# A change to a kernel

A Trainium2 kernel in raw Bass. Each change is traced through the code before it is run; then its result is given, and at the end why.

## The inputs

From the reference program:

~~~python
D_MODEL = 1024
BATCH = 1
SEQ = 256
DEPTH = 1
HEAD_DIM = 64
BLK = 128
NEG_INF = -1e30
SWA_WINDOW = 128
A_Q_HEADS = 4
A_KV_HEADS = 2
A_GROUP = A_Q_HEADS // A_KV_HEADS
A_COLS = (A_Q_HEADS + 2 * A_KV_HEADS) * HEAD_DIM
DILATED_PAIRS = ((128, 1), (512, 4), (2048, 16))
B_N_GROUPS = len(DILATED_PAIRS)
B_HEADS_PER_GROUP = 4
B_HEADS = B_N_GROUPS * B_HEADS_PER_GROUP
B_COLS = 3 * B_HEADS * HEAD_DIM
SEQ_ALIGN = BLK * max(d for _, d in DILATED_PAIRS)
C_HEADS = 8
C_NOPE = 64
C_ROPE = 32
C_V = 64
Q_LORA = 256
KV_LORA = 128
ROPE_THETA = 10000.0
C_COLS = Q_LORA + KV_LORA + C_ROPE
N_IN = A_COLS + B_COLS + C_COLS
D_MIX = A_Q_HEADS * HEAD_DIM + B_HEADS_PER_GROUP * HEAD_DIM + C_HEADS * C_V
N_BUCKETS = 32
MAX_DISTANCE = 2048
N_BIAS_HEADS = A_Q_HEADS + B_HEADS
N_GROUPS = 4
EXPERTS_PER_GROUP = 8
N_EXPERTS = N_GROUPS * EXPERTS_PER_GROUP
TOP_K = 2
D_EXPERT = 256
ROW_BLK = 256
DEEPNORM_ALPHA = (2 * DEPTH) ** 0.25
DEEPNORM_BETA = (8 * DEPTH) ** -0.25
def setup_inputs(seed=0):
    out = dict(first_inputs(seed))
    for name, value in second_inputs(seed + 1).items():
        if name != "x":
            out[name + "_2"] = value
    return out
def setup_inputs(seed=0):
    import zlib
    import numpy as np
    out = dict(_drawn_inputs(seed))
    spreads = {}
    factors = {'sinks': 7.357,
     'rel_bias': 2.99,
     'mla_q_norm': 4.641,
     'b_route_group': 4.45,
     'gqa_q_norm_2': 8.0,
     'gqa_k_norm_2': 8.0,
     'mem_norm_2': 8.0,
     'diff_lambda_2': 2.882,
     'diff_subln_2': 8.0,
     'b_route_expert': 2.982}
    for name, (base, spread) in spreads.items():
        noise = np.random.default_rng([zlib.crc32(name.encode()), seed]).standard_normal(out[name].shape)
        drawn = base * np.exp(spread * noise) if base else spread * noise
        out[name] = __import__('jax').numpy.asarray(drawn.astype(out[name].dtype))
    for name, factor in factors.items():
        out[name] = (out[name] * factor).astype(out[name].dtype)
    return out
~~~

## The kernel

This version passes the check below. Parts that the changes do not touch are left out, as marked.

~~~python
import math
from contextlib import ExitStack
import numpy as np
import concourse.bass as bass
from concourse import mybir
F32 = mybir.dt.float32
BF16 = mybir.dt.bfloat16
F32R = mybir.dt.float32r
I32 = mybir.dt.int32
ALU = mybir.AluOpType
ACT = mybir.ActivationFunctionType
X = mybir.AxisListType.X
P = 128
T = 256
D = 1024
KC = D // P
COLS = 256
SLOT = KC * COLS
RING = 12
NEG = -1.0e30
LOW = -3.0e38
HD = 64
# ... lines 23 to 29 left out
BIAS_HEADS = A_HEADS + B_HEADS * B_GROUPS
VALS = 3 * P - 1
GROUPS, PER_GROUP = 4, 8
EXPERTS = GROUPS * PER_GROUP
# ... lines 34 to 36 left out
AT_ONCE = 4
PLACES = P // AT_ONCE
BUNCHES = EXPERTS // AT_ONCE
ROUNDS = T // PLACES
ABSENT = -1024.0
# ... lines 42 to 45 left out
GATE_TILES = (9, 10, 11, 17, 18, 19, 22, 23)
# ... lines 47 to 128 left out
PIECES = {f"bunch{b}_{k}": 2 for b in range(BUNCHES) for k in range(GATE_UP)}
def slot_of(n):
    if n < FIRST_EXPERT:
        return n % MIXERS_RING
    return EXPERT_SLOTS[n - FIRST_EXPERT] if n < FIRST2 else (n - FIRST2) % MIXERS_RING
def bunch_item(b, j):
# ... lines 135 to 141 stand in the diff
    jobs = [("xt", k) for k in range(4)] + [("bias",), ("cnat", 0), ("cnat", 1), ("vec",)]
    jobs += [("tile1", n) for n in range(4)]
    jobs += [("ct",), ("tile1", 4), ("ckt",), ("avn",), ("cq", 0, 0), ("cq", 0, 1), ("cq", 1, 0), ("cq", 1, 1)]
    jobs += [("tile1", 5)] + [("ck", k) for k in range(4)] + [("cv", 0), ("cv", 1)]
    jobs += [("tile1", 10)] + [("cqt", k) for k in range(4)] + [("tile1", 11)]
    turns.append((jobs, None))
# ... lines 148 to 152 left out
    for n, s in enumerate(steps):
        turns.append((fill[n:n + 1], s))
    for h in range(B_HEADS):
# ... lines 156 to 162 stand in the diff
        turned = [[("xt2", l, tt, half) for half in range(2)] for tt in range(2)]
        if l == 0:
            jobs = [("mk", l, 0), ("mk", l, 1), ("mv", l, 0)] + turned[0] + turned[1] + [("mv", l, 1)]
        else:
            jobs = turned[0] + [("mk", l, 0)] + turned[1] + [("mk", l, 1)]
        for n in range(6):
            jobs.append(("tile2", l, n))
# ... lines 170 to 175 left out
        before, behind = ([[] for _ in range(len(steps) + 2)] for _ in range(2))
# ... lines 177 to 195 left out
JOBS = [job for jobs, _ in TURNS for job in jobs]
JOB = {job: n for n, job in enumerate(JOBS)}
BY_DVE = [job[0] in TAKEN_BY_DVE for job in JOBS]
def taken(n):
    return sum(BY_DVE[m] == BY_DVE[n] for m in range(n + 1))
# ... lines 201 to 212 left out
    for n, (kind, l, h) in enumerate(STEPS):
# ... lines 214 to 227 left out
    kind = job[0]
# ... lines 229 to 237 left out
    if kind in ("mk", "mv"):
# ... lines 239 to 250 left out
OF_TILES, OF_ITEMS = ("tile1", "tile2"), ("bv", "y1", "y2")
SPLITS = []
# ... lines 253 to 264 left out
    before = [UNIT_OWNER[u - UNITS] for u, owner in enumerate(UNIT_OWNER) if owner == split and u >= UNITS]
# ... lines 266 to 288 left out
MIX_PARTS = [[(4, 8), (0, 3), (3, 4)]] + [[(0, 7), (7, 8)]] * LAYERS
# ... lines 290 to 293 left out
def build(nc, ins, out):
    ctx = ExitStack()
    with ctx:
        def sb(name, shape, dt=F32):
            return ctx.enter_context(nc.sbuf_tensor(name, shape, dt))
        def sem(name):
            return ctx.enter_context(nc.semaphore(name))
# ... lines 301 to 317 left out
        bias = sb("bias", [P, BIAS_HEADS * T])
        probs = sb("probs", [P, 2 * 1152])
# ... lines 320 to 327 left out
        router = router_w[:, :].rearrange("p (k n) -> p k n", k=KC)
        flags = sb("flags", [P, 2 * (ROUNDS - 1) * BUNCHES + 2], I32)
        psum = ctx.enter_context(nc.psum_tensor("psum", [P, 8, 512], F32))
        def bank(n):
            return psum[:, n, :]
        def c_(name):
            a, b = CONST[name]
            return const[:, a:b]
        ident, swap, headsum, before = c_("ident"), c_("swap"), c_("headsum"), c_("before")
        slots = ring[:, :].rearrange("p (s k n) -> p s k n", s=RING, k=KC)
        x2 = x_nat[:, :].rearrange("p (t d) -> p t d", t=2)
        x4 = x_nat[:, :].rearrange("p (t k q) -> p t k q", t=2, k=KC)
        xT3 = xT[:, :].rearrange("p (k t) -> p k t", k=KC)
        y_nat = tiles[:, 0:2048].rearrange("p (t d) -> p t d", t=2)
        xT_1 = k_c[:, :].rearrange("p (k t) -> p k t", k=KC)
        mix3 = mixT[:, :].rearrange("p (k t) -> p k t", k=KC)
        a_high3, x_low3, mix_low3 = (a[:, :].rearrange("p (k t) -> p k t", k=KC) for a in (a_high, x_low, mix_low))
        def split_of(n):
            wide = P if SPLITS[n][0] in OF_TILES else COLS
# ... lines 347 to 380 left out
        places4 = tiles[:, 0:256].rearrange("p (t e s) -> p t e s", t=2, e=AT_ONCE)
        places2 = tiles[:, 0:256].rearrange("p (t s) -> p t s", t=2)
        weighed4 = tiles[:, 256:512].rearrange("p (t e s) -> p t e s", t=2, e=AT_ONCE)
# ... lines 384 to 398 left out
        x4 = x_nat[:, :].rearrange("p (t k q) -> p t k q", t=2, k=KC)
        used = [0]
        def col(n, rows_=P):
            a = used[0]
            used[0] += n
            assert used[0] <= 256
# ... lines 405 to 411 stand in the diff
        mem_sq, mem_rs = col(2), col(2)
        x_sq, x_rs = col(2), col(2)
        y_sq, y_ms, y_rs = col(8), col(2), col(2)
        lam_s, lam_e, neg_lam = col(4), col(4), col(2)
        lam_p = v_nat[:, 1024:1280]
        sub_g = col(2)
# ... lines 418 to 431 left out
        def rcol(n):
            a = rt[0]
# ... lines 434 to 440 stand in the diff
        e_mx1, e_mx2, e_t, e_x, w_1, w_2 = rcol(2), rcol(2), rcol(2), rcol(2), rcol(2), rcol(2)
        chosen, gates, rank = rcol(64), rcol(64), rcol(64)
        cnt_b, more_f, scan = rcol(BUNCHES), rcol(56), rcol(56)
        any_more = rcol(1)
        ones = rcol(P)
        rank3 = rank.rearrange("p (t e) -> p t e", t=2)
        gates3 = gates.rearrange("p (t e) -> p t e", t=2)
        chosen3 = chosen.rearrange("p (t e) -> p t e", t=2)
# ... lines 449 to 451 left out
        loaded = [sem(f"loaded{s}") for s in range(EXPERT_RING)]
        x_in, const_in, vec_in, small_in = sem("x_in"), sem("const_in"), sem("vec_in"), sem("small_in")
        const_rest_in = sem("const_rest_in")
        ln1_in, ln2_in, post_in = sem("ln1_in"), sem("ln2_in"), sem("post_in")
        table_in, bias_out, bias_in, mem_in = sem("table_in"), sem("bias_out"), sem("bias_in"), sem("mem_in")
        bias_b_in = sem("bias_b_in")
        p_ready = sem("p_ready")
        p_act, p_dve = sem("p_act"), sem("p_dve")
        setup = sem("setup")
        c_sums, c_rstd, c_scaled = sem("c_sums"), sem("c_rstd"), sem("c_scaled")
        qc_roped, kc_roped = sem("qc_roped"), sem("kc_roped")
        scores, maxed, exped = sem("scores"), sem("maxed"), sem("exped")
        normed, turned, turned_out = sem("normed"), sem("turned"), sem("turned_out")
        o_ready, o_out = sem("o_ready"), sem("o_out")
        mem_sum, mem_scaled = sem("mem_sum"), sem("mem_scaled")
        mem_turned, memT_out = sem("mem_turned"), sem("memT_out")
# ... lines 468 to 473 stand in the diff
        gu_ready, gate_exped, hidden_done = sem("gu_ready"), sem("gate_exped"), sem("hidden_done")
        hT_ready, hT_out = sem("hT_ready"), sem("hT_out")
        y_ready, y0_out, y1_out, summed = sem("y_ready"), sem("y0_out"), sem("y1_out"), sem("summed")
        more_in, more_down_in, more_used = sem("more_in"), sem("more_down_in"), sem("more_used")
        moe_done = sem("moe_done")
        x_scaled = sem("x_scaled")
        y_sum, y_rstd, x_done = sem("y_sum"), sem("y_rstd"), sem("x_done")
        lam_sum, lam_exp = sem("lam_sum"), sem("lam_exp")
        sigmoid = sem("sigmoid")
        roped, squared, gate_silu, gated = sem("roped"), sem("squared"), sem("gate_silu"), sem("gated")
        o_squared, sub_done, k_copied = sem("o_squared"), sem("sub_done"), sem("k_copied")
        router_in, latent_in = sem("router_in"), sem("latent_in")
        highs, lows = sem("highs"), sem("lows")
        x_highs, x_lows, mix_highs, mix_lows = sem("x_highs"), sem("x_lows"), sem("mix_highs"), sem("mix_lows")
        act_chain, dve_chain, moe_chain = sem("act_chain"), sem("dve_chain"), sem("moe_chain")
        stored = sem("stored")
        def rope_nth(l, n):
            order = [j[2] for j in JOBS if j[0] == "swap" and j[1] == l]
            return l * len(order) + order.index(n) + 1
        def silu_nth(l, n):
            order = [j[2] for j in JOBS if j[0] == "tile2" and j[1] == l and j[2] in GATE_TILES]
            return l * len(order) + order.index(n) + 1
        def hsq_nth(l, n):
            order = [j[2] for j in JOBS if j[0] == "hsq" and j[1] == l]
# ... lines 498 to 500 left out
        def _(sp):
# ... lines 502 to 531 left out
            def used_up(n):
                if n in LAST_SPLIT:
                    sp.wait_ge(lows, LAST_SPLIT[n] + 1)
                else:
                    sp.wait_ge(p_ready, LAST_JOB[ITEMS[n]] + 1)
# ... lines 537 to 543 left out
            def free_for_experts(n):
# ... lines 545 to 550 left out
                elif k < RING - 1:
                    owners = {UNIT_OWNER[u] for u in range(units_before(OPENING[1])) if u % UNITS // 2 == (k - 5) % 3}
                    sp.wait_ge(p_ready, max(max(users(n)) for n in owners) + 1)
# ... lines 554 to 558 left out
                    sp.wait_ge(maxed, STEP[("B", 0, B_HEADS - 1)] + 1)
                elif k == PROBS_T:
                    sp.wait_ge(o_ready, LAST_OUT_1)
# ... lines 562 to 568 stand in the diff
                free_for_experts(n)
                b, j = divmod(n - FIRST_EXPERT, PER_BUNCH)
                e = b * AT_ONCE + j % AT_ONCE
                to = expert_slot(n)
                if j < GATE_UP:
                    half = j // AT_ONCE
# ... lines 575 to 581 left out
            sp.dma_start(ident, ins["const_table"][:, 0:P]).then_inc(const_in, 16)
            sp.dma_start(x2, ins["x"][0].rearrange("(t p) d -> p t d", p=P)).then_inc(x_in, 16)
            for n in range(FIRST_EXPERT):
# ... lines 585 to 587 left out
                if n == 2:
                    sp.dma_start(const[:, P:N_CONST], ins["const_table"][:, P:N_CONST]).then_inc(const_rest_in, 16)
                    sp.wait_ge(p_dve, taken(JOB[("bias",)]))
                    sp.dma_start(bias_dram, bias_sb).then_inc(bias_out, 16)
                if n == 3:
                    sp.dma_start(w_uq, ins["w_uq"][0].rearrange("(k p) n -> p k n", p=P)).then_inc(latent_in, 16)
                    sp.dma_start(w_ukv, ins["w_ukv"][0]).then_inc(latent_in, 16)
# ... lines 595 to 601 left out
            with sp.If(some):
                with sp.Fori(0, ROUNDS - 1) as r:
                    with sp.Fori(0, BUNCHES) as g:
                        flag = sp.value_load(flags[0:1, bass.ds(r * BUNCHES + g, 1)], min_val=0, max_val=1)
                        with sp.If(flag):
                            n = sp.value_load(flags[0:1, bass.ds(r * BUNCHES + g + 56, 1)], min_val=0, max_val=55)
                            sp.wait_ge(y_ready, n * 2 + 2 * BUNCHES)
# ... lines 609 to 631 left out
        def _(pool):
            def small_loads():
                def vec(at, n, src):
                    pool.dma_start(vec_rows[at:at + n, 0:src.shape[1]], src).then_inc(vec_in, 16)
                vec(0, 16, ins["pre_norm_2"].rearrange("l (k q) -> (l k) q", q=P))
                vec(16, 16, ins["mem_norm_2"].rearrange("l (k q) -> (l k) q", q=P))
                vec(32, 2, ins["mla_q_norm"].rearrange("l (k q) -> (l k) q", q=P))
                vec(34, 1, ins["mla_kv_norm"])
                for at, name in ((35, "diff_subln_2"), (37, "gqa_q_norm_2"), (39, "gqa_k_norm_2")):
# ... lines 641 to 649 stand in the diff
            pool.dma_start(router[:, :, 0:GROUPS],
                           ins["w_route_group"][0].rearrange("(k p) n -> p k n", p=P)).then_inc(router_in, 16)
            for g in range(GROUPS):
                pool.dma_start(router[:, :, GROUPS + PER_GROUP * g:GROUPS + PER_GROUP * (g + 1)],
                               ins["w_route_expert"][0, g].rearrange("(k p) n -> p k n", p=P)).then_inc(router_in, 16)
            pool.wait_ge(bias_out, 16)
            pool.wait_ge(p_ready, JOB[("cv", 1)] + 1)
            pool.dma_start(bias3[:, A_HEADS:BIAS_HEADS, :], shifted_rows(A_HEADS, BIAS_HEADS - A_HEADS)
                           ).then_inc(bias_b_in, 16)
            for n, name in enumerate(("ln1_g", "ln1_b")):
                pool.dma_start(ln_row[:, n, :], ins[name][0].partition_broadcast(P)).then_inc(ln1_in, 16)
            pool.wait_ge(gu_half, 1)
            pool.dma_start(mem_nat, ins["mem_2"][0].rearrange("(t p) d -> p t d", p=P)).then_inc(mem_in, 16)
            pool.wait_ge(gu_ready, 1 + FIRST_SLOTS.index(LN_ROWS) // PER_BUNCH)
            for n, name in enumerate(("ln2_g", "ln2_b")):
                pool.dma_start(ln_row[:, n, :], ins[name][0].partition_broadcast(P)).then_inc(ln2_in, 16)
            pool.wait_ge(p_ready, JOB[("mv", 0, 1)] + 1)
# ... lines 667 to 670 left out
        def _(pe):
# ... lines 672 to 686 left out
            def natural_product(dst, job, low, order, waits):
# ... lines 688 to 696 left out
            def output_product(dst, job, phase):
                order = [k for a, b in MIX_PARTS[phase] for k in range(a, b)]
                waits = {a: mix_part(phase, n) for n, (a, b) in enumerate(MIX_PARTS[phase])}
                return natural_product(dst, job, mix_low3, order, waits if job[-2:] == (0, 0) else {})
            def from_act(job):
                pe.wait_ge(p_act, taken(JOB[job]))
            def from_dve(job):
                pe.wait_ge(p_dve, taken(JOB[job]))
# ... lines 705 to 710 left out
            def turn4(dst, src4, k):
                for c in range(2):
                    for tt in range(2):
                        mm = pe.transpose(dst[:, c * T + tt * P:c * T + tt * P + P], src4[:, tt, 2 * k + c, :], ident)
                return mm
            def run(job, j):
                kind = job[0]
                dst = bank(6 + j % 2)
                if j >= 2:
                    if BY_DVE[j - 2]:
                        pe.wait_ge(p_dve, taken(j - 2))
                    else:
                        pe.wait_ge(p_act, taken(j - 2))
# ... lines 724 to 734 left out
                elif kind == "bias":
                    pe.wait_ge(table_in, 48)
                    pe.wait_ge(setup, 1)
# ... lines 738 to 798 left out
                                       start=(k == 0), stop=(k == KC - 1))
                elif kind == "mv":
# ... lines 801 to 828 stand in the diff
                    for c in range(4):
                        mm = pe.matmul(dst[:, P * c:P * c + P], x4[:, tt, 4 * half + c, :],
# ... lines 831 to 851 left out
                mm.then_inc(p_ready, 1)
# ... lines 853 to 860 left out
            def run_scores(step):
# ... lines 862 to 871 left out
                elif kind == "C":
                    from_act(("cqt", 3))
                    pe.wait_ge(setup, 2)
# ... lines 875 to 995 left out
            def gather_half(half):
                dst = bank(4 + half)
                for c in range(4):
                    k = 4 * half + c
                    for tt in range(2):
                        mm = pe.matmul(dst[:, P * c:P * c + P],
                                       x2[:, tt, :].rearrange("p (q k) -> p k q", k=KC)[:, k, :],
                                       places2[:, tt, :], start=(tt == 0), stop=(tt == 1))
                mm.then_inc(gathered_ready, 1)
# ... lines 1005 to 1048 left out
            def turn_memory(k):
                pe.wait_ge(mem_scaled, 2)
                turn4(bank(4), mem4, k).then_inc(mem_turned, 1)
            def more_bunch(n):
                i = n + BUNCHES
                pe.wait_ge(placed, i + 1)
                gather()
                pe.wait_ge(gathered_out, 2 * i + 2)
                for e in range(AT_ONCE):
                    pe.wait_ge(more_in, n * (32 * AT_ONCE) + 32 * (e + 1))
# ... lines 1059 to 1070 left out
                for e in range(AT_ONCE):
                    pe.wait_ge(more_down_in, n * (16 * AT_ONCE) + 16 * (e + 1))
                    for half in range(2):
                        for k in range(2):
                            a = D * k + 512 * half
                            mm = pe.matmul(bank((7, 5)[half])[PLACES * e:PLACES * e + PLACES, :],
                                           hiddenT[:, k, PLACES * e:PLACES * e + PLACES], more_d[:, a:a + 512],
                                           start=(k == 0), stop=(k == 1))
                        if e == AT_ONCE - 1:
                            mm.then_inc(y_ready, 1)
                    if e < AT_ONCE - 1:
                        mm.then_inc(more_used, 1)
                pe.wait_ge(y0_out, i + 1)
# ... lines 1084 to 1097 stand in the diff
                        for m in range(4):
                            pe.matmul(bank(m), diagonal[:, P * (m // 2):P * (m // 2) + P],
                                      x2[:, m // 2, 512 * (m % 2):512 * (m % 2) + 512],
                                      start=True, stop=False, skip_group_check=True)
                    if b + 1 < BUNCHES:
                        if b > MEM_AT:
                            pe.wait_ge(memT_out, b - MEM_AT)
                        pe.wait_ge(placed, b + 2)
# ... lines 1106 to 1112 left out
                    pe.wait_ge(back_out, min(b + 2, BUNCHES))
                    pe.wait_ge(gathered_out, 2 * min(b + 2, BUNCHES))
# ... lines 1115 to 1163 left out
        def _(act):
            chain = [0]
            def link(ins_):
                chain[0] += 1
                ins_.then_inc(act_chain, 1)
                act.wait_ge(act_chain, chain[0])
            act.preload_act_table_set("natural_log_exp_and_others")
            act.dma_start(bucket_sb[:, 0:VALS], ins["const_bucket"]).then_inc(table_in, 16)
            act.dma_start(rel_sb, ins["rel_bias"]).then_inc(table_in, 16)
            act.dma_start(unseen_sb, ins["const_unseen"]).then_inc(table_in, 16)
            def take(job, j):
                kind = job[0]
                src = bank(6 + j % 2)
# ... lines 1177 to 1186 stand in the diff
                    n = job[1]
                    q = n < 2 or 4 <= n < 10
                    op = act.activation(tile3[:, n, :], src[:, 0:T], ACT.Copy, scale=(HD ** -0.5 if q else 1.0))
                elif kind == "avn":
                    op = act.activation(va, src[:, 0:256].rearrange("p (t n) -> p t n", t=2), ACT.Copy)
# ... lines 1192 to 1247 left out
            def gate_sigmoid(l, n):
                e = exp_tile(n)
                act.wait_ge(p_act, taken(JOB[("tile2", l, n)]))
                link(act.activation(e, e, ACT.Ln, bias=1.0))
                act.activation(e, e, ACT.Exp, scale=-1.0).then_inc(sigmoid, 1)
            def exps(step):
# ... lines 1254 to 1283 left out
                else:
                    s = bank(b0 % 3)
                    for tt in range(2):
                        op = act.activation(pr[:, T * tt:T * tt + T], s[:, T * tt:T * tt + T], ACT.Exp,
                                            bias=n_[:, tt:tt + 1], scale=HD ** -0.5, accum_out=s_[:, tt:tt + 1])
# ... lines 1289 to 1327 left out
            def x_high(phase, part):
# ... lines 1329 to 1333 left out
                act.activation(a_high3[own], (xT3 if phase else xT_1)[own], ACT.Copy).then_inc(x_highs, 1)
            def mix_high(phase, part):
                if part == 0:
                    act.wait_ge(p_ready, max(users(SPLIT[("y1", 0) if phase == 0 else ("y2", phase - 1, 0)] - 1)) + 1)
# ... lines 1338 to 1341 left out
                act.activation(a_high3[:, own, :], mix3[:, own, :], ACT.Copy).then_inc(mix_highs, 1)
# ... lines 1343 to 1363 left out
            def hidden_out(i, src):
                act.wait_ge(hT_ready, i + 1)
                act.activation(hiddenT, src[:, 0:256].rearrange("p (k s) -> p k s", k=2), ACT.Copy).then_inc(hT_out, 1)
            def y_half(i):
                act.wait_ge(y_ready, 2 * i + 1)
                act.activation(y_e[:, 0:512], bank(7), ACT.Copy).then_inc(y0_out, 1)
# ... lines 1370 to 1376 left out
            def experts():
# ... lines 1378 to 1401 left out
                act.wait_ge(y_ready, 2 * BUNCHES)
# ... lines 1403 to 1408 left out
            for jobs, what in TURNS:
# ... lines 1410 to 1416 left out
                for job in jobs:
# ... lines 1418 to 1432 left out
                    if not BY_DVE[j]:
# ... lines 1434 to 1443 left out
                        if job == ("tile2", 0, 3):
                            act.wait_ge(lam_sum, 1)
# ... lines 1446 to 1452 stand in the diff
                        act.activation(e_x, e_t, ACT.Exp).then_inc(route_x, 1)
                    if job[0] == "tile2" and job[2] in GATE_TILES:
# ... lines 1455 to 1487 left out
        def _(dve):
            chain = [0]
            def link(ins_):
                chain[0] += 1
                ins_.then_inc(dve_chain, 1)
                dve.wait_ge(dve_chain, chain[0])
# ... lines 1494 to 1504 left out
            dve.memset(zeros_b[:, :], 0.0).then_inc(setup, 1)
# ... lines 1506 to 1513 left out
            def lambda_sums():
                dve.wait_ge(small_in, 64)
# ... lines 1516 to 1521 left out
            def latent_sums():
                dve.wait_ge(p_act, taken(JOB[("cnat", 1)]))
# ... lines 1524 to 1546 left out
            def latent_rope():
                dve.wait_ge(p_act, taken(JOB[("cq", 1, 1)]))
# ... lines 1549 to 1557 left out
            def take(job, j):
                kind = job[0]
                src = bank(6 + j % 2)
                dve.wait_ge(p_ready, j + 1)
                if kind == "bias":
                    dve.wait_ge(table_in, 48)
                    dve.tensor_tensor(bias_sb, src[0:BIAS_HEADS, 0:VALS], unseen_sb, ALU.add).then_inc(p_dve, 1)
                elif kind == "y1":
                    s, tt = job[1:]
# ... lines 1567 to 1588 stand in the diff
                    cos, sin = (("cos_lin", "sin_lin") if n < 6 else ("cos_ax", "sin_ax"))
                    tl = tile3[:, n, :]
                    if n >= 12:
                        dve.wait_ge(p_act, taken(JOB[("hsq", l, n)]))
                    else:
                        dve.wait_ge(p_act, taken(JOB[("tile2", l, n)]))
# ... lines 1595 to 1598 left out
                    op.then_inc(p_dve, 1)
                    dve.wait_ge(p_dve, taken(j))
# ... lines 1601 to 1605 left out
            def exchange(l):
                dve.wait_ge(roped, rope_nth(l, 15))
                dve.wait_ge(p_act, taken(JOB[("vn", l, 16)]))
# ... lines 1609 to 1711 left out
            def scaled(n, tt):
                dve.wait_ge(ln_rstd, 2 * n + tt + 1)
                xs = x2[:, tt, :]
                dve.scalar_tensor_tensor(xs, xs, ln_rs[:, tt:tt + 1], ln_row[:, 1, :], ALU.mult, ALU.add
                                         ).then_inc(ln_done, 1)
# ... lines 1717 to 1752 stand in the diff
                link(dve.tensor_scalar(w_1, e_x, 1.0, None, ALU.add))
                link(dve.tensor_tensor(w_1, w_1, g_sum, ALU.mult))
                link(dve.reciprocal(w_1, w_1))
                link(dve.tensor_tensor(w_2, w_1, e_x, ALU.mult))
                ww = [a.unsqueeze(2).to_broadcast([P, 2, EXPERTS]) for a in (w_1, w_2)]
                one1, one2 = (a.rearrange("p (t n) -> p t n", t=2) for a in (e_one1, e_one2))
                link(dve.tensor_tensor(gates3, one1, ww[0], ALU.mult))
                link(dve.tensor_tensor(m3, one2, ww[1], ALU.mult))
                link(dve.tensor_tensor(gates, gates, e_m, ALU.add))
            def more_rounds():
                dve.wait_ge(p_dve, taken(JOB[("rank",)]))
# ... lines 1764 to 1772 left out
                while d < n:
                    link(dve.tensor_copy(b[:, 0:d], a[:, 0:d]))
                    link(dve.tensor_tensor(b[:, d:n], a[:, d:n], a[:, 0:n - d], ALU.add))
                    a, b = b, a
                    d *= 2
                link(dve.tensor_copy(flags[:, 0:n], more_f))
# ... lines 1779 to 1801 stand in the diff
            def hidden_of(i, then):
                dve.wait_ge(gate_exped, i + 1)
                then(dve.tensor_scalar(gate_e, gate_e, 1.0, None, ALU.add))
                then(dve.reciprocal(gate_e, gate_e))
                then(dve.tensor_tensor(gate_e, gate_e, bank(6)[:, 0:DE], ALU.mult))
# ... lines 1807 to 1810 left out
            def more_bunch(n, g, r):
# ... lines 1812 to 1817 left out
                places(g, r, mlink)
                dve.wait_ge(summed, i)
                back_copy(i, backs[0])
# ... lines 1821 to 1827 stand in the diff
                for b in range(BUNCHES):
                    hidden_of(b, link)
                    if b + 1 < BUNCHES:
                        back_copy(b + 1, backs[(b + 1) % 2])
                    if b + 2 < BUNCHES:
                        places(b + 2, None, link)
# ... lines 1834 to 1880 left out
            def sub_norm(l, n):
                dve.wait_ge(p_act, taken(JOB[("hso", l, n)]))
# ... lines 1883 to 1891 left out
            def gained(l, m, tt):
                if (m, tt) == (0, 0):
                    dve.wait_ge(post_in, 32)
                dve.wait_ge(p_act, taken(JOB[("y2", l, m, tt)]))
                own = slice(COLS * m, COLS * m + COLS)
                return dve.tensor_tensor(y_nat[:, tt, own], y_nat[:, tt, own], post_row[:, l, own], ALU.mult)
            def end_layer(l, tt):
                dve.wait_ge(p_act, taken(JOB[("y2", l, 3, tt)]))
                dve.tensor_reduce(y_ms[:, tt:tt + 1], y_sq[:, 4 * tt:4 * tt + 4], X, ALU.add).then_inc(y_sum, 1)
                link(gained(l, 3, tt))
                dve.wait_ge(y_rstd, 2 * l + tt + 1)
                dve.scalar_tensor_tensor(x2[:, tt, :], y_nat[:, tt, :], y_rs[:, tt:tt + 1], x2[:, tt, :],
                                         ALU.mult, ALU.add).then_inc(x_done, 1)
# ... lines 1905 to 1907 left out
            for jobs, what in TURNS:
# ... lines 1909 to 1932 left out
                for job in jobs:
                    if job == ("cnat", 0):
# ... lines 1935 to 1937 left out
                        dve.tensor_copy(causal_b[:, :], c_("causal")).then_inc(setup, 1)
# ... lines 1939 to 1944 left out
                        latent_sums()
                    if job == ("tile1", 2):
# ... lines 1947 to 1952 stand in the diff
                        for part in (2 * job[2], 2 * job[2] + 1):
                            x_low_part(job[1] + 1, part)
                    if job == ("cq", 1, 1):
                        latent_rope()
                    if job[:2] == ("y1", 3):
                        dve.wait_ge(p_dve, taken(j))
# ... lines 1959 to 1966 stand in the diff
                        dve.wait_ge(lam_exp, 1)
                        le = lam_e.rearrange("p (l a) -> p l a", l=2)
                        link(dve.tensor_tensor(neg_lam, le[:, :, 1], le[:, :, 0], ALU.subtract))
                        for l in range(LAYERS):
                            dve.tensor_scalar(neg_lam[:, l:l + 1], neg_lam[:, l:l + 1], -LAMBDA_INIT[l], None, ALU.add)
# ... lines 1972 to 2024 left out
~~~

## The check

Each version is built for the chip and then run in the instruction-level simulator with its race detector on. The run must end, and the outputs must be finite and agree with the reference within bounds. A version can fail by a data race, a semaphore race, a deadlock, NaN or inf, wrong values, a read of memory that it has not written, or a refusal by the build. The simulator fills memory that was never written with NaN and refuses most reads of bytes that still belong to an earlier tile.

## Change 1, to the kernel above

~~~diff
--- before.py
+++ after.py
@@ -135,7 +135,7 @@
     return FIRST_EXPERT + PER_BUNCH * b + j
 def all_loaded(n):
     return 16 * sum(PIECES.get(ITEMS[m], 1) for m in range(n + 1) if slot_of(m) == slot_of(n))
-TAKEN_BY_DVE = ("bias", "xt2", "y1", "logit", "logitT", "rank", "swap")
+TAKEN_BY_DVE = ("bias", "xt2", "y1", "logit", "rank", "swap")
 Y_ORDER = ((0, 0), (0, 1), (1, 0), (1, 1), (2, 0), (3, 0), (2, 1), (3, 1))
 def schedule():
     turns = []
@@ -156,7 +156,9 @@
         turns.append((fill[12 + h:13 + h], ("B", 0, h)))
     turns += [([], None), ([], None)]
     jobs = [("y1", s, tt) for s, tt in Y_ORDER]
-    jobs += [("x1t", k) for k in range(4)] + [("logit",), ("logitT",), ("rank",)]
+    for tt in range(2):
+        jobs += [("x1t", tt, 0), ("x1t", tt, 1), ("logit", tt)]
+    jobs += [("rank",)]
     turns.append((jobs, None))
     turns.append(([], "experts"))
     for l in range(LAYERS):
@@ -405,7 +407,7 @@
             return small[0:rows_, a:a + n]
         eps6, eps5 = col(1), col(1)
         sink = col(A_HEADS)
-        route_b = col(1)
+        route_row = col(GROUPS + EXPERTS)
         c_sq, c_rs = col(4), col(4)
         mx, nm, sm, sink_e = col(2 * 8), col(2 * 4), col(2 * 4), col(2 * 2)
         ln_stats, ln_mv, ln_rs = col(2 * 12), col(4), col(2)
@@ -434,7 +436,6 @@
             rt[0] += n
             assert rt[0] <= 2048
             return probs[:, a:a + n]
-        logitT_sb = rcol(T)
         lg = rcol(72).rearrange("p (t n) -> p t n", t=2)
         g_mx, g_sc, g_one, g_dif, g_exp, g_sum = rcol(2), rcol(8), rcol(8), rcol(8), rcol(8), rcol(2)
         e_m, e_sc, e_one1, e_one2 = rcol(64), rcol(64), rcol(64), rcol(64)
@@ -468,6 +469,7 @@
         ln_var, ln_rstd, ln_done = sem("ln_var"), sem("ln_rstd"), sem("ln_done")
         route_dif, route_exp, route_m, route_x = sem("route_dif"), sem("route_exp"), sem("route_m"), sem("route_x")
         chosen_done, routed = sem("chosen_done"), sem("routed")
+        ranked, located = sem("ranked"), sem("located")
         placed, gathered_ready, gathered_out = sem("placed"), sem("gathered_ready"), sem("gathered_out")
         back_ready, back_out = sem("back_ready"), sem("back_out")
         gu_half = sem("gu_half")
@@ -562,7 +564,7 @@
                 elif k == LN_ROWS:
                     sp.wait_ge(ln_done, 2)
                 elif k == X_T:
-                    sp.wait_ge(p_ready, JOB[("logit",)] + 1)
+                    sp.wait_ge(p_ready, JOB[("logit", 1)] + 1)
                 else:
                     sp.wait_ge(p_ready, JOB[("y1", 3, 1)] + 1)
             def load_expert(n):
@@ -641,9 +643,11 @@
                     for j in range(2):
                         pool.dma_start(vec_rows[at:at + 2, HD * j:HD * j + HD], ins[name]).then_inc(vec_in, 16)
                 pool.dma_start(sink, ins["sinks"][0].partition_broadcast(P)).then_inc(small_in, 16)
-                pool.dma_start(route_b[0:GROUPS, :], ins["b_route_group"].rearrange("o g -> g o")).then_inc(small_in, 16)
-                pool.dma_start(route_b[GROUPS:GROUPS + EXPERTS, :],
-                               ins["b_route_expert"].rearrange("o g e -> (g e) o")).then_inc(small_in, 16)
+                pool.dma_start(route_row[:, 0:GROUPS], ins["b_route_group"][0].partition_broadcast(P)
+                               ).then_inc(small_in, 16)
+                pool.dma_start(route_row[:, GROUPS:GROUPS + EXPERTS],
+                               ins["b_route_expert"].rearrange("o g e -> (o g e)").partition_broadcast(P)
+                               ).then_inc(small_in, 16)
                 pool.dma_start(lam_p, ins["diff_lambda_2"].rearrange("l a d -> (l a d)").partition_broadcast(P)
                                ).then_inc(small_in, 16)
             small_loads()
@@ -801,28 +805,26 @@
                     l, tt = job[1:]
                     mm = natural(dst[:, 0:256], memT[l], tt, slot(f"mem_v{l}"), 0, 256)
                 elif kind == "x1t":
-                    pe.wait_ge(ln_done, 2)
-                    mm = turn4(dst, x4, job[1])
+                    tt, half = job[1:]
+                    pe.wait_ge(ln_done, tt + 1)
+                    for c in range(4):
+                        mm = pe.transpose(dst[:, P * c:P * c + P], x4[:, tt, 4 * half + c, :], ident)
                 elif kind == "logit":
-                    from_act(("x1t", 3))
+                    tt = job[1]
                     pe.wait_ge(router_in, 16 * (1 + GROUPS))
                     for k in range(KC):
-                        mm = pe.matmul(dst[0:GROUPS + EXPERTS, 0:T], router[:, k, :], xT3[:, k, :],
+                        if k % 4 == 0:
+                            from_act(("x1t", tt, k // 4))
+                        mm = pe.matmul(dst[:, 0:GROUPS + EXPERTS], xT3[:, k, P * tt:P * tt + P], router[:, k, :],
                                        start=(k == 0), stop=(k == KC - 1))
-                elif kind == "logitT":
-                    from_dve(("logit",))
-                    n = GROUPS + EXPERTS
-                    for tt in range(2):
-                        mm = pe.transpose(dst[:, n * tt:n * tt + n], logitT_sb[0:n, P * tt:P * tt + P],
-                                          ident[0:n, 0:n])
                 elif kind == "rank":
                     pe.wait_ge(chosen_done, 1)
                     e = EXPERTS
                     pe.matmul(dst[:, 0:e], before, chosen3[:, 0, :], start=True, stop=True)
                     pe.matmul(dst[:, e:2 * e], before, chosen3[:, 1, :], start=True, stop=False)
-                    pe.matmul(dst[:, e:2 * e], ones, chosen3[:, 0, :], start=False, stop=True)
-                    pe.matmul(dst[:, 2 * e:3 * e], ones, chosen3[:, 0, :], start=True, stop=False)
-                    mm = pe.matmul(dst[:, 2 * e:3 * e], ones, chosen3[:, 1, :], start=False, stop=True)
+                    pe.matmul(dst[:, e:2 * e], ones, chosen3[:, 0, :], start=False, stop=True).then_inc(ranked, 1)
+                    for tt in range(2):
+                        mm = pe.matmul(bank(3)[:, 0:e], ones, chosen3[:, tt, :], start=(tt == 0), stop=(tt == 1))
                 elif kind == "xt2":
                     l, tt, half = job[1:]
                     pe.wait_ge(x_scaled, 2 * l + tt + 1)
@@ -1084,14 +1086,15 @@
                 pe.wait_ge(y1_out, i + 1)
                 add_back(backs[0])
             def experts():
+                pe.wait_ge(setup, 2)
+                pe.wait_ge(located, 1)
+                gather_half(0)
                 pe.wait_ge(p_dve, taken(JOB[("rank",)]))
-                pe.wait_ge(setup, 2)
-                pe.wait_ge(placed, 1)
-                gather_half(0)
                 for b in range(BUNCHES):
                     gate_up(b, 0)
                     if b == 0:
                         gather_half(1)
+                        pe.wait_ge(placed, 1)
                         turn_weighed()
                     gate_up(b, 1)
                     if b == 0:
@@ -1177,10 +1180,13 @@
                 act.wait_ge(p_ready, j + 1)
                 if kind == "vec":
                     op = act.activation(vecs[:, :], src[:, 0:41], ACT.Copy)
-                elif kind in ("xt", "x1t"):
+                elif kind == "xt":
                     k = job[1]
-                    to = xT_1 if kind == "xt" else xT3
-                    op = act.activation(to[:, 2 * k:2 * k + 2, :], src.rearrange("p (c t) -> p c t", c=2), ACT.Copy)
+                    op = act.activation(xT_1[:, 2 * k:2 * k + 2, :], src.rearrange("p (c t) -> p c t", c=2), ACT.Copy)
+                elif kind == "x1t":
+                    tt, half = job[1:]
+                    op = act.activation(xT3[:, 4 * half:4 * half + 4, P * tt:P * tt + P],
+                                        src.rearrange("p (c t) -> p c t", c=4), ACT.Copy)
                 elif kind == "cnat":
                     op = act.activation(c_nat[:, job[1], :], src[:, 0:C_COLS], ACT.Copy)
                 elif kind == "tile1":
@@ -1446,7 +1452,7 @@
                             act.activation(lam_e, lam_s, ACT.Exp).then_inc(lam_exp, 1)
                     elif job[:2] == ("y1", 3):
                         layer_stats(0, job[2])
-                    elif job[0] == "logitT":
+                    elif job == ("logit", 1):
                         act.wait_ge(route_dif, 1)
                         act.activation(g_exp, g_dif, ACT.Exp).then_inc(route_exp, 1)
                         act.wait_ge(route_m, 1)
@@ -1567,22 +1573,16 @@
                     xs = x2[:, tt, 256 * s:256 * s + 256]
                     dve.scalar_tensor_tensor(xs, xs, ALPHA, src[:, 0:256], ALU.mult, ALU.add).then_inc(p_dve, 1)
                 elif kind == "logit":
-                    n = GROUPS + EXPERTS
-                    dve.tensor_scalar(logitT_sb[0:n, :], src[0:n, 0:T], route_b[0:n, :], None, ALU.add
+                    dve.wait_ge(small_in, 64)
+                    dve.tensor_tensor(lg[:, job[1], :], src[:, 0:GROUPS + EXPERTS], route_row, ALU.add
                                       ).then_inc(p_dve, 1)
-                elif kind == "logitT":
-                    dve.tensor_copy(lg, src[:, 0:72].rearrange("p (t n) -> p t n", t=2)).then_inc(p_dve, 1)
                 elif kind == "xt2":
                     l, tt, half = job[1:]
                     g = vecs[:, 8 * l + 4 * half:8 * l + 4 * half + 4].unsqueeze(2).to_broadcast([P, 4, P])
                     dve.tensor_tensor(xT3[:, 4 * half:4 * half + 4, P * tt:P * tt + P],
                                       src.rearrange("p (c t) -> p c t", c=4), g, ALU.mult).then_inc(p_dve, 1)
                 elif kind == "rank":
-                    e = EXPERTS
-                    link(dve.tensor_tensor(rank, src[:, 0:2 * e], chosen, ALU.mult))
-                    link(dve.tensor_scalar(e_sc, chosen, -ABSENT, ABSENT, ALU.mult, ALU.add))
-                    link(dve.tensor_tensor(rank, rank, e_sc, ALU.add))
-                    dve.tensor_reduce(cnt_b, src[:, 2 * e:3 * e].rearrange("p (b e) -> p b e", b=BUNCHES), X, ALU.max
+                    dve.tensor_reduce(cnt_b, bank(3)[:, 0:EXPERTS].rearrange("p (b e) -> p b e", b=BUNCHES), X, ALU.max
                                       ).then_inc(p_dve, 1)
                 elif kind == "swap":
                     l, n = job[1:]
@@ -1717,36 +1717,45 @@
             def first_of(one, score, best, values3, n):
                 def wide(a):
                     return a.unsqueeze(2).to_broadcast([P, 2, n])
-                order = c_("first32")[:, EXPERTS - n:EXPERTS].unsqueeze(1).to_broadcast([P, 2, n])
+                order = c_("first32")[:, EXPERTS - n:EXPERTS]
                 one3, score3 = (a.rearrange("p (t n) -> p t n", t=2) for a in (one, score))
                 link(dve.tensor_reduce(best, values3, X, ALU.max))
-                link(dve.tensor_tensor(score3, values3, wide(best), ALU.is_equal))
-                link(dve.tensor_tensor(score3, score3, order, ALU.mult))
+                for tt in range(2):
+                    op = dve.scalar_tensor_tensor(score3[:, tt], values3[:, tt], best[:, tt:tt + 1], order,
+                                                  ALU.is_equal, ALU.mult)
+                link(op)
                 link(dve.tensor_reduce(e_t, score3, X, ALU.max))
                 link(dve.tensor_tensor(one3, score3, wide(e_t), ALU.is_equal))
-            def route():
-                dve.memset(ones, 1.0)
-                dve.wait_ge(p_dve, taken(JOB[("logitT",)]))
+            def choose():
+                dve.wait_ge(p_dve, taken(JOB[("logit", 1)]))
                 g3, e3 = lg[:, :, 0:GROUPS], lg[:, :, GROUPS:GROUPS + EXPERTS]
                 first_of(g_one, g_sc, g_mx, g3, GROUPS)
+                link(dve.tensor_scalar(g_sc, g_one, -NEG, NEG, ALU.mult, ALU.add))
+                m4 = e_m.rearrange("p (t g e) -> p t g e", t=2, g=GROUPS)
+                shut = g_sc.rearrange("p (t g) -> p t g", t=2)
+                for tt in range(2):
+                    op = dve.tensor_tensor(m4[:, tt], e3[:, tt, :].rearrange("p (g e) -> p g e", g=GROUPS),
+                                           shut[:, tt, :].unsqueeze(2).to_broadcast([P, GROUPS, PER_GROUP]), ALU.add)
                 gw = g_mx.unsqueeze(2).to_broadcast([P, 2, GROUPS])
                 dve.tensor_tensor(g_dif.rearrange("p (t n) -> p t n", t=2), g3, gw, ALU.subtract
                                   ).then_inc(route_dif, 1)
-                m4 = e_m.rearrange("p (t g e) -> p t g e", t=2, g=GROUPS)
-                s4 = e_sc.rearrange("p (t g e) -> p t g e", t=2, g=GROUPS)
-                one = g_one.rearrange("p (t g) -> p t g", t=2)
-                for tt in range(2):
-                    ow = one[:, tt, :].unsqueeze(2).to_broadcast([P, GROUPS, PER_GROUP])
-                    ev = e3[:, tt, :].rearrange("p (g e) -> p g e", g=GROUPS)
-                    dve.tensor_tensor(m4[:, tt], ev, ow, ALU.mult)
-                    link(dve.tensor_scalar(s4[:, tt], ow, -NEG, NEG, ALU.mult, ALU.add))
-                link(dve.tensor_tensor(e_m, e_m, e_sc, ALU.add))
+                link(op)
                 m3 = e_m.rearrange("p (t n) -> p t n", t=2)
                 first_of(e_one1, e_sc, e_mx1, m3, EXPERTS)
                 link(dve.scalar_tensor_tensor(e_m, e_one1, 3.0 * NEG, e_m, ALU.mult, ALU.add))
                 first_of(e_one2, e_sc, e_mx2, m3, EXPERTS)
                 dve.tensor_tensor(chosen, e_one1, e_one2, ALU.add).then_inc(chosen_done, 1)
+                dve.wait_ge(chosen_done, 1)
+                dve.tensor_scalar(e_sc, chosen, -ABSENT, ABSENT, ALU.mult, ALU.add)
                 dve.tensor_tensor(e_t, e_mx2, e_mx1, ALU.subtract).then_inc(route_m, 1)
+            def locate_first(src):
+                dve.wait_ge(ranked, 1)
+                link(dve.tensor_tensor(rank, src[:, 0:2 * EXPERTS], e_sc, ALU.add))
+                for tt in range(2):
+                    op = located_in(0, None, tt)
+                op.then_inc(located, 1)
+            def gates_of():
+                m3 = e_m.rearrange("p (t n) -> p t n", t=2)
                 dve.wait_ge(route_exp, 1)
                 link(dve.tensor_reduce(g_sum, g_exp.rearrange("p (t n) -> p t n", t=2), X, ALU.add))
                 dve.wait_ge(route_x, 1)
@@ -1779,23 +1788,28 @@
                 link(dve.tensor_copy(flags[:, n:2 * n], a))
                 dve.tensor_copy(flags[:, 2 * n:2 * n + 1], any_more).then_inc(routed, 1)
             LINKS = 4
-            def places(g, r, then):
+            def located_in(g, r, tt):
                 if isinstance(g, int):
-                    rk, gt = (a[:, :, AT_ONCE * g:AT_ONCE * g + AT_ONCE] for a in (rank3, gates3))
+                    rk = rank3[:, tt, AT_ONCE * g:AT_ONCE * g + AT_ONCE]
                     pl = c_("places")[:, 0:PLACES]
                 else:
-                    rk, gt = (a[:, :, bass.ds(g * AT_ONCE, AT_ONCE)] for a in (rank3, gates3))
+                    rk = rank3[:, tt, bass.ds(g * AT_ONCE, AT_ONCE)]
                     at = CONST["places"][0] + PLACES
                     pl = const[:, bass.ds(r * PLACES + at, PLACES)]
-                pw = pl.unsqueeze(1).to_broadcast([P, AT_ONCE, PLACES])
+                return dve.tensor_tensor(places4[:, tt], rk.unsqueeze(2).to_broadcast([P, AT_ONCE, PLACES]),
+                                         pl.unsqueeze(1).to_broadcast([P, AT_ONCE, PLACES]), ALU.is_equal)
+            def weigh(g):
                 for tt in range(2):
-                    rw = rk[:, tt, :].unsqueeze(2).to_broadcast([P, AT_ONCE, PLACES])
-                    op = dve.tensor_tensor(places4[:, tt], rw, pw, ALU.is_equal)
+                    gt = (gates3[:, tt, AT_ONCE * g:AT_ONCE * g + AT_ONCE] if isinstance(g, int)
+                          else gates3[:, tt, bass.ds(g * AT_ONCE, AT_ONCE)])
+                    op = dve.tensor_tensor(weighed4[:, tt], places4[:, tt],
+                                           gt.unsqueeze(2).to_broadcast([P, AT_ONCE, PLACES]), ALU.mult)
+                op.then_inc(placed, 1)
+            def places(g, r, then):
+                for tt in range(2):
+                    op = located_in(g, r, tt)
                 then(op)
-                for tt in range(2):
-                    gw = gt[:, tt, :].unsqueeze(2).to_broadcast([P, AT_ONCE, PLACES])
-                    op = dve.tensor_tensor(weighed4[:, tt], places4[:, tt], gw, ALU.mult)
-                op.then_inc(placed, 1)
+                weigh(g)
             def back_copy(i, to):
                 dve.wait_ge(back_ready, i + 1)
                 dve.tensor_copy(to, bank(7)[:, 0:256]).then_inc(back_out, 1)
@@ -1821,7 +1835,9 @@
                 hidden_of(i, mlink)
                 y_half(i)
             def experts():
-                places(0, None, link)
+                gates_of()
+                dve.wait_ge(located, 1)
+                weigh(0)
                 back_copy(0, backs[0])
                 places(1, None, link)
                 more_rounds()
@@ -1947,6 +1963,8 @@
                         latent_norm()
                     if job == ("ct",):
                         lambda_sums()
+                    if job == ("rank",):
+                        locate_first(bank(6 + j % 2))
                     if BY_DVE[j]:
                         take(job, j)
                     if job[0] == "xt2" and job[3] == 1:
@@ -1959,8 +1977,10 @@
                         moments(job[2], x_half)
                         centred(0, job[2], ln1_in, x_half)
                         scaled(0, job[2])
-                    if job == ("logitT",):
-                        route()
+                    if job == ("x1t", 0, 0):
+                        dve.memset(ones, 1.0)
+                    if job == ("logit", 1):
+                        choose()
                     if job[0] == "tile2" and job[2] in GATE_TILES:
                         gates_due.append(job[1:])
                     if job == ("tile2", 0, 3):
~~~

### Trace

**1. The diff, hunk by hunk.**
- `TAKEN_BY_DVE` loses "logitT".
- `schedule`: `x1t` becomes `(tt, half)`, `logit` becomes `(tt)`. The order is x1t(0,0), x1t(0,1), logit 0, x1t(1,0), x1t(1,1), logit 1, rank.
- `small`: `route_b` (1 column) becomes `route_row` (36 columns).
- `probs`: `logitT_sb` (256 columns) goes, so later `rcol` names move down.
- New semaphores `ranked` and `located`.
- The sp X_T wait now uses `("logit", 1)`.
- Pool: the two bias DMAs become broadcasts into `route_row`.
- PE jobs: x1t per half, logits with tokens on partitions, rank counts to `bank(3)`.
- PE `experts`: gather half 0 waits on `located`; the `placed` wait moves down.
- ACT: x1t copies into an `xT3` quarter; the exp pair hangs on logit 1.
- DVE: logit, rank, `first_of`, `choose`, `locate_first`, `gates_of`, `located_in`, `weigh`, and the loop hooks.

**2. Space.** The printed `col` calls now sum to 2+4+36+8+36+30+20+10+2 = 148 of 256. Some `col` lines may lie in lines 418 to 431, which are left out, so the total cannot be formed. `probs` use falls by 256 columns.

**3. Bias load.** There are four small DMAs: sinks, group, expert, lambda. 4×16 = 64, and the logit take has `dve.wait_ge(small_in, 64)`. Columns 0:4 and 4:36 are all written, on 128 partitions. The order (g e) matches the router columns `GROUPS + PER_GROUP * g`.

**4. x1t.** For tt=0, half=1, PE transposes `x4[:, 0, 4..7, :]` into columns 0:512 of one bank, and ACT copies them to `xT3[:, 4:8, 0:128]`. For tt=1 the target is columns 128:256. Is `ln_done` ≥ 1 enough for tt=0? DVE calls `scaled(0, job[2])` after y1(3,0) and later after y1(3,1), so the first increment belongs to tt=0. Bank reuse is covered by the j-2 wait in `run`, whose `taken` counts are recomputed from `BY_DVE`.

**5. logit.** The output is [128, 36]: stationary `xT3[:, k, 128tt:+128]`, moving `router[:, k, :]`. The waits at k=0 and k=4 name the two quarters just in time. DVE adds `route_row` into `lg[:, tt, :]`, and one PSUM input is legal. X_T reload waits for logit 1's `p_ready`, which follows the last `xT3` read.

**6. `first_of` and the mask.** `(values == best) * order` equals the old two instructions. Both tt writes precede `link(op)`, and that wait covers the earlier instruction because the Trainium skill calls VectorE a strict FIFO. `g_sc = g_one*1e30 - 1e30` is 0 or -1e30 and is linked. `e_m` is then the score or about -1e30, as before. `link(op)` comes after the `g_dif` instruction, yet the increment sits on the second `m4` write, so both halves are covered before `first_of` reads `m3`.

**7. The rank matmuls.** Columns 0:32 start; columns 32:64 start, clearing only bits; then accumulate. `ranked` rises on that third matmul, after both needed products. The counts move to bank 3, with start at tt=0 and stop at tt=1. So DVE may read bank 6 or 7 while PE writes bank 3: different banks, no collision. Bank 3's next printed writer is the diagonal product in `experts`, after `pe.wait_ge(p_dve, taken(JOB[("rank",)]))`. Earlier users of bank 3 lie in omitted lines.

**8. `ones`.** `dve.memset(ones, 1.0)` runs at x1t(0,0) and has no increment. PE reads it after `chosen_done`, an increment by a much later DVE instruction behind many links. That closes it.

**9. `e_sc`.** The end of `choose` reads:
`dve.tensor_tensor(chosen, ...).then_inc(chosen_done, 1)`, `dve.wait_ge(chosen_done, 1)`, `dve.tensor_scalar(e_sc, chosen, ...)`, `dve.tensor_tensor(e_t, ...).then_inc(route_m, 1)`.
The `e_sc` write has no increment. Its next reader is `link(dve.tensor_tensor(rank, src[:, 0:2 * EXPERTS], e_sc, ALU.add))` in `locate_first`, whose only wait is `ranked` ≥ 1. Does `ranked` imply that `e_sc` has landed? PE raises it after `chosen_done` ≥ 1, which is raised before `e_sc` is even issued, and after the j-2 wait, which is on ACT's x1t(1,1). Neither depends on `e_sc`.

The following `e_t` instruction raises `route_m`, and its completion would cover `e_sc`. But `route_m` is waited on by ACT alone. ACT answers through `route_x`, and DVE waits on that in `gates_of`, after `locate_first`. Between `choose` and the rank hook the printed loop has only job-specific branches for other jobs. The old code had `link(dve.tensor_scalar(e_sc, chosen, ...))`; that link is gone and nothing printed replaces it.

**10. Does same-engine order save it?** The Trainium skill's VectorE page says the drain does not make a same-engine read-after-write safe, and that a semaphore or one intervening DVE instruction removes the stale read on silicon. `e_t` does intervene, and PE's three matmuls take time, so the values would likely be right. That is timing, not a semaphore order, and the check includes a race detector. This write and read of `e_sc` have no completion edge between them.

**11. Rank values.** An unchosen rank is now count - 1024, at most 255 - 1024 = -769, never equal to a place from 0 up. A chosen rank is unchanged. No wrong value here.

**12. `located`, `placed` and cycles.** `located` rises once, after both tt writes of `places4`. PE gathers half 0 from it, then waits for the rank take, which DVE issues next and which needs only PE's `p_ready`, already queued. `placed` = 1 comes from `weigh(0)` after `gates_of`; that needs `route_exp` and `route_x`, which ACT raises without further PE work. PE waits for it after gather half 1 and before `turn_weighed`. `places(1)` overwrites `places4` only after `back_copy(0)` sees `back_ready`, which follows both gather halves. No cycle appears.

**13. `gates_of`.** `weigh(0)` reads gates behind `link`, and `places4` after `dve.wait_ge(located, 1)`. `more_rounds` still waits for `p_dve` of rank before `cnt_b`. In `more_bunch`, `places` keeps `then(op)` between locating and weighing.

**14. Weighing.** The layouts, counts and handshakes close on the printed lines. The one access left open is `e_sc` in step 9: written on DVE, read on DVE, with the only intervening wait satisfied by a chain that starts before the write. It is structural, the same on every schedule. The doubt is whether the detector accepts queue order with an instruction in between, or whether an omitted loop line carries a DVE self-wait. The forecast is a data race on `e_sc`, met at the `rank` add.

Verdict before the run: it fails with a data race (chance of passing: 27 in 100).

### Result

The version failed with a data race.

~~~text
RaceCondition: Single-core race (core 0)
READ(probs) without proper synchronization with prior op WRITE(probs) which is DVE instruction #258, but this READ is only synchronized with DVE instructions through #257.
Prior Instruction I-7097 : DVE TensorScalarPtr wait:S[chosen_done]>=1 out=[dt.float32@probs_set+172:[[2304, 128], [1, 64]]] in=[dt.float32@probs_set+376:[[2304, 128], [1, 64]], 1024, -1024] op0=AluOpType.mult reverse0=False op1=AluOpType.add reverse1=False apply_transpose=False is_tensor_scalar_addr=False is_scalar_tensor_tensor=False is_tensor_tensor_scan=False negate_second_output=False 
Current Instruction I-7100 : DVE TensorTensor wait:S[ranked]>=1 out=[dt.float32@probs_set+504:[[2304, 128], [1, 64]]] in=[dt.float32@psum_set+3584:[[4096, 128], [1, 64]], dt.float32@probs_set+172:[[2304, 128], [1, 64]]] op=AluOpType.add  update:S[dve_chain]++1
~~~

## Trying a fix

Step 9 found it: DVE #258 is the unlinked `e_sc` write at `probs` offset 172, and the `rank` add (I-7100), waiting on `ranked`, is ordered only through #257. A repair must make DVE wait for that write; `link` restores the removed wait at its producer.

~~~diff
--- before.py
+++ after.py
@@ -1747,5 +1747,5 @@
                 dve.tensor_tensor(chosen, e_one1, e_one2, ALU.add).then_inc(chosen_done, 1)
                 dve.wait_ge(chosen_done, 1)
-                dve.tensor_scalar(e_sc, chosen, -ABSENT, ABSENT, ALU.mult, ALU.add)
+                link(dve.tensor_scalar(e_sc, chosen, -ABSENT, ABSENT, ALU.mult, ALU.add))
                 dve.tensor_tensor(e_t, e_mx2, e_mx1, ALU.subtract).then_inc(route_m, 1)
             def locate_first(src):
~~~

The `dve_chain` increment now sits on the `e_sc` write and DVE waits for it before `e_t`, so the `rank` add is ordered after that write. The write itself needs only `chosen_done`, so the wait closes no cycle, and no space total changes. The remaining risk is a fault hidden behind this first one: earlier users of bank 3, or the moved `located` and `placed` handshakes around `places4`. The printed waits cover these, so a pass is likely. Chance of passing: 82 in 100.

The patched version passed the check.

The run confirms that the linked `e_sc` write clears the race and that the rest of the change passes; the patched version was not run on a chip. `e_t`, and with it `route_m` and ACT's exp, now waits for that write. `dve.wait_ge(route_m, 1)` in `locate_first` would also order the read. The forecast's "The printed waits cover these" is too strong: the earlier users of bank 3, and the increment of `back_ready` that guards the reuse of `places4`, lie in left-out lines, so those parts were guesses.

## Why change 1 failed

The rule, from the message and the Trainium skill's VectorE page, is that a dependent read on the same engine needs a semaphore wait or an explicit drain. Before the change, `link(dve.tensor_scalar(e_sc, chosen, -ABSENT, ABSENT, ALU.mult, ALU.add))` in the rank take supplied it. That page also measures one intervening DVE op as removing the stale read, and `e_t` stands between, so a stale value on a chip looks unlikely but is not run.

The trace in hindsight. Step 9 decided it, by following `ranked` back to `chosen_done` and finding the `e_sc` write outside that chain. Step 10 rightly parted the silicon observation from the required edge.

The recounts hold: 148 printed columns, 4×16 = 64, 255 - 1024 = -769. Steps 2 and 7 left matters to omitted lines (any remaining `col` calls, earlier users of bank 3). Step 12 rests on them too, without saying so: the increment of `back_ready` is not printed. The failing run settles step 14's doubts: the detector does not accept queue order with an instruction between, and no omitted line carried a covering DVE wait. The patched version keeps the bank 3 counts and the early gather, so those pass in the simulator.

To carry over. When a VectorE write loses the wait that followed it, and no explicit drain stands between it and its dependent reader, check that some wait between them traces back to an increment on that write or on a later VectorE compute instruction, not only to an earlier one.
